# A change to a kernel

A Trainium2 kernel in Tile. Each change is traced through the code before it is run; then its result is given, and at the end why.

## The inputs

From the reference program:

~~~python
D_MODEL = 2048
BATCH = 1
SEQ = 256
DEPTH = 1
MEM_LEN = 256
HEAD_DIM = 128
H_HGRN = 6
H_FOX = 6
H_MEM = 4
W_HGRN = H_HGRN * HEAD_DIM
W_FOX = H_FOX * HEAD_DIM
W_MEM = H_MEM * HEAD_DIM
D_FF = 128 * ((8 * D_MODEL // 3 + 127) // 128)
CHUNK = 64
Q_BLOCK = 128
N_BRANCH = 3
EPS = 1e-6
IN_SIZES = (W_HGRN, W_HGRN, W_HGRN, W_HGRN,
            W_FOX, W_FOX, W_FOX, H_FOX,
            W_MEM)
IN_COLS = sum(IN_SIZES)
IN_SPLITS = tuple(int(s) for s in np.cumsum(IN_SIZES)[:-1])
kernel_name = "hybrid_hgrn2_fox_mem_macaron"
_drawn_inputs = setup_inputs
def setup_inputs(seed: int = 0) -> dict:
    key = jax.random.key(seed)
    ks = jax.random.split(key, 32)
    L = DEPTH
    def dense(k, fan_in, fan_out):
        return jax.random.normal(k, (L, fan_in, fan_out), jnp.float32) * fan_in ** -0.5
    def gain(k, n):
        return 1.0 + 0.05 * jax.random.normal(k, (L, n), jnp.float32)
    return {
        "x": jax.random.normal(ks[0], (BATCH, SEQ, D_MODEL), jnp.float32),
        "mem": jax.random.normal(ks[1], (BATCH, MEM_LEN, D_MODEL), jnp.float32),
        "ffn1_pre": gain(ks[2], D_MODEL),
        "ffn1_post": gain(ks[3], D_MODEL),
        "ffn1_wg": dense(ks[4], D_MODEL, D_FF),
        "ffn1_wu": dense(ks[5], D_MODEL, D_FF),
        "ffn1_wd": dense(ks[6], D_FF, D_MODEL),
        "mix_pre": gain(ks[7], D_MODEL),
        "mix_post": gain(ks[8], D_MODEL),
        "mem_norm": gain(ks[9], D_MODEL),
        "w_in": dense(ks[10], D_MODEL, IN_COLS),
        "hgrn_lb": 0.1 * jax.random.normal(ks[11], (DEPTH + 1, W_HGRN), jnp.float32),
        "hgrn_gnorm": gain(ks[12], W_HGRN),
        "fox_fb": 1.0 + 0.1 * jax.random.normal(ks[13], (L, H_FOX), jnp.float32),
        "w_mem_kv": dense(ks[14], D_MODEL, 2 * W_MEM),
        "w_hgrn_out": dense(ks[15], W_HGRN, D_MODEL),
        "w_fox_out": dense(ks[16], W_FOX, D_MODEL),
        "w_mem_out": dense(ks[17], W_MEM, D_MODEL),
        "w_gate": dense(ks[18], D_MODEL, N_BRANCH * D_MODEL),
        "w_o": dense(ks[19], D_MODEL, D_MODEL),
        "ffn2_pre": gain(ks[20], D_MODEL),
        "ffn2_post": gain(ks[21], D_MODEL),
        "ffn2_wg": dense(ks[22], D_MODEL, D_FF),
        "ffn2_wu": dense(ks[23], D_MODEL, D_FF),
        "ffn2_wd": dense(ks[24], D_FF, D_MODEL),
    }
def setup_inputs(seed=0):
    import zlib
    import numpy as np
    out = dict(_drawn_inputs(seed))
    spreads = {}
    factors = {'mem_norm': 8.0, 'hgrn_lb': 64.0, 'fox_fb': 192.768, 'ffn2_post': 3.498, 'hgrn_gnorm': 8.0}
    for name, (base, spread) in spreads.items():
        noise = np.random.default_rng([zlib.crc32(name.encode()), seed]).standard_normal(out[name].shape)
        drawn = base * np.exp(spread * noise) if base else spread * noise
        out[name] = __import__('jax').numpy.asarray(drawn.astype(out[name].dtype))
    for name, factor in factors.items():
        out[name] = (out[name] * factor).astype(out[name].dtype)
    return out
~~~

## The kernel

This version passes the check below.

~~~python
from contextlib import ExitStack
import numpy as np
import concourse.bass as bass
import concourse.tile as tile
from concourse import mybir
from concourse._compat import with_exitstack
F32 = mybir.dt.float32
F32R = mybir.dt.float32r
I32 = mybir.dt.int32
AF = mybir.ActivationFunctionType
ALU = mybir.AluOpType
AX = mybir.AxisListType
PSUM = bass.MemoryType.PSUM
P = 128
D = 2048
T = 256
KD = D // P
DFF = 5504
EPS = 1e-6
HD = 128
QS = float(HD) ** -0.5
W3 = 384
LEVELS = (1, 2, 4, 8, 16, 32, 64)
N_SLOT = 20
N_TMP = 7
N_RAW = 3
N_SPLIT = 6
N_ACC = 5
N_TP = 3
BIG = 6
def constants():
    ident = np.eye(P, dtype=np.float32)
    r = np.arange(P)
    causal = np.where(r[None, :] <= r[:, None], 0.0, -3.0e38).astype(np.float32)
    masks = np.zeros((P, len(LEVELS), 64), np.int32)
    for i, m in enumerate(LEVELS):
        node = np.arange(64) // m
        masks[:, i, :] = ((r[:, None] // (2 * m)) == node[None, :]) & ((r[:, None] % (2 * m)) < m)
    return {
        "c_ident": ident,
        "c_causal": causal,
        "c_masks": masks.reshape(P, len(LEVELS) * 64),
    }
@with_exitstack
def layer(ctx: ExitStack, tc: tile.TileContext, a, out: bass.AP):
    nc = tc.nc
    V, S, G, PE = nc.vector, nc.scalar, nc.gpsimd, nc.tensor
    const = ctx.enter_context(tc.tile_pool(name="const", bufs=1))
    pool = ctx.enter_context(tc.tile_pool(name="pool", bufs=2))
    psp = ctx.enter_context(tc.tile_pool(name="psp", bufs=1, space=PSUM))
    dram = ctx.enter_context(tc.tile_pool(name="dram", bufs=1, space=bass.MemoryType.DRAM))
    uid = [0]
    def nm(s):
        uid[0] += 1
        return f"{s}_{uid[0]}"
    def slot(shape, dt=F32, s="s"):
        return pool.tile(shape, dt, tag="slot", bufs=N_SLOT, name=nm(s))
    def tmp(shape, s="t"):
        return pool.tile(shape, F32, tag="tmp", bufs=N_TMP, name=nm(s))
    def small(shape, s="sm"):
        return pool.tile(shape, F32, tag="small", bufs=24, name=nm(s))
    def acc(w):
        return psp.tile([P, 512], F32, tag="acc", bufs=N_ACC, name=nm("acc"))[:, :w]
    def tp(*shape):
        n = int(np.prod(shape))
        t = psp.tile([P, 512], F32, tag="tp", bufs=N_TP, name=nm("tp"))[:, :n]
        if len(shape) == 2:
            t = t.rearrange("p (a b) -> p a b", b=shape[1])
        return t
    def f32(ap):
        return ap.bitcast(F32)
    ident = const.tile([P, P], F32, name="ident")
    S.dma_start(out=ident, in_=a["c_ident"])
    warm = const.tile([P, P], F32, name="warm")
    V.memset(warm, 0.0)
    at = {}
    def columns(rows, q):
        n_row = sum(n for _, n in rows)
        vrow = const.tile([n_row, P], F32, name=nm("vrow"))
        vec = const.tile([P, n_row], F32, name=nm("vec"))
        o = 0
        for name, n in rows:
            q.dma_start(out=vrow[o:o + n, :], in_=a[name].rearrange("l (r c) -> (l r) c", c=P))
            at[name] = (vec, o)
            o += n
        def turn():
            pv = tp(n_row)
            PE.transpose(pv, vrow, ident[:n_row, :n_row])
            V.tensor_copy(vec, pv)
        return turn
    turn_first = columns([("mem_norm", 16), ("ffn1_pre", 16)], S)
    turn_rest = columns([("mix_pre", 16), ("ffn2_pre", 16), ("hgrn_lb", 12), ("hgrn_gnorm", 6)], G)
    def col(name, i, n):
        vec, o = at[name]
        return vec[:, o + i:o + i + n]
    causal = const.tile([P, P], F32, name="causal")
    masks = const.tile([P, len(LEVELS), 64], I32, name="masks")
    fb = const.tile([6, 1], F32, name="fb")
    def rsqrt(ss, d, n=1, factor=1.0):
        v, s, r, b, q = (small([P, n]) for _ in range(5))
        V.tensor_scalar(v, ss, 1.0 / d, EPS, ALU.mult, ALU.add)
        S.activation(s, v, AF.Sqrt)
        V.reciprocal(r, s)
        if n == 1:
            V.tensor_scalar(b, r, r, v, ALU.mult, ALU.mult)
            V.tensor_scalar(b, b, -0.5, 1.5, ALU.mult, ALU.add)
            V.tensor_scalar(q, r, b, factor, ALU.mult, ALU.mult)
        else:
            V.tensor_tensor(b, r, r, ALU.mult)
            V.tensor_tensor(b, b, v, ALU.mult)
            V.tensor_scalar(b, b, -0.5, 1.5, ALU.mult, ALU.add)
            V.tensor_tensor(q, r, b, ALU.mult)
        return q
    def sumsq(src, dst):
        j = tmp([P, 512], "junk")
        S.activation(j[:, :src.shape[-1]], src, AF.Square, accum_out=dst)
    def split(hi, lo, src):
        S.activation(hi, src, AF.Copy)
        V.tensor_tensor(lo, src, f32(hi), ALU.subtract)
    def transposed(src, n):
        p = tp(n, P)
        for i in range(n):
            PE.transpose(p[:, i, :], src[:, i * P:(i + 1) * P], ident)
        return p
    def split_T(hi, lo, src, n, gain=None):
        p = transposed(src, n)
        if gain is None:
            split(hi, lo, p)
            return
        for i in range(n):
            g = gain[:, i:i + 1]
            S.activation(hi[:, i, :], p[:, i, :], AF.Copy, scale=g)
            V.scalar_tensor_tensor(lo[:, i, :], p[:, i, :], g, f32(hi[:, i, :]), ALU.mult, ALU.subtract)
    def linear(lhs, nk, chunks, evac, head=2, tail=4, by_chunk=None, before=None, kb=None):
        width = sum(w for _, _, w in chunks)
        kb = kb or max(1, 2048 // width)
        kh = max(1, 1024 // width)
        span = []
        for _, _, w in chunks:
            o = span[-1].stop if span else 0
            span.append(slice(o, o + w))
        parts = {}
        def load(k0, n):
            raw = pool.tile([P, 2048], F32, tag="raw", bufs=N_RAW, name=nm("raw"))[:, :n * width]
            raw = raw.rearrange("p (k c) -> p k c", c=width)
            off = 0
            runs = []
            for W, c, w in chunks:
                if runs and runs[-1][0] is W and runs[-1][1] + runs[-1][2] == c:
                    runs[-1][2] += w
                else:
                    runs.append([W, c, w])
            for W, c, w in runs:
                src = W[k0 * P:(k0 + n) * P, c:c + w].rearrange("(k p) c -> p k c", p=P)
                nc.sync.dma_start(out=raw[:, :, off:off + w], in_=src)
                off += w
            for j in range(0, n, kh):
                m = min(kh, n - j)
                hi = pool.tile([P, 1024], F32R, tag="whi", bufs=N_SPLIT, name=nm("whi"))[:, :m * width]
                lo = pool.tile([P, 1024], F32R, tag="wlo", bufs=N_SPLIT, name=nm("wlo"))[:, :m * width]
                hi = hi.rearrange("p (k c) -> p k c", c=width)
                lo = lo.rearrange("p (k c) -> p k c", c=width)
                split(hi, lo, raw[:, j:j + m, :])
                for i in range(m):
                    parts[k0 + j + i] = (hi[:, i, :], lo[:, i, :])
        batches = [min(head, nk)]
        while sum(batches) < nk:
            left = nk - sum(batches)
            batches.append(left if left <= tail else min(2, left - tail))
        loaded = 0
        ps = [None, None]
        k0 = 0
        for bi, nb in enumerate(batches):
            last = bi == len(batches) - 1
            if before is not None:
                before(k0)
            while loaded < k0 + nb:
                n = min(kb, nk - loaded)
                load(loaded, n)
                loaded += n
            for t in range(2):
                if bi == 0:
                    ps[t] = [acc(w) for _, _, w in chunks]
                whole = [list(range(len(chunks)))]
                for cs in ([[c] for c in whole[0]] if last and by_chunk else whole):
                    for k in range(k0, k0 + nb):
                        lh, ll = lhs(k, t)
                        wh, wl = parts[k]
                        for c in cs:
                            sl = span[c]
                            PE.matmul(ps[t][c], lh, wh[:, sl], start=(k == 0), stop=False)
                            PE.matmul(ps[t][c], lh, wl[:, sl], start=False, stop=False)
                        for c in cs:
                            PE.matmul(ps[t][c], ll, wh[:, span[c]], start=False, stop=(k == nk - 1))
                    if last and by_chunk:
                        by_chunk(t, cs[0], ps[t][cs[0]])
                if last:
                    evac(t, ps[t])
            k0 += nb
    def new_uT():
        r = []
        for t in range(2):
            h = pool.tile([P, KD, P], F32R, tag=f"uh{t}", bufs=1, name=nm("uh"))
            l = pool.tile([P, KD, P], F32R, tag=f"ul{t}", bufs=1, name=nm("ul"))
            r.append((h, l))
        return r
    def from_uT(u):
        return lambda k, t: (u[t][0][:, k, :], u[t][1][:, k, :])
    def gain_rows(g):
        t = [slot([P, 1024], F32, "gp") for _ in range(2)]
        for h in range(2):
            G.dma_start(out=t[h], in_=g[0, h * 1024:(h + 1) * 1024].partition_broadcast(P))
        return t
    def closer(y, gp, factor, resid, keep, gname, final):
        ss = [small([P, 4], "ss") for _ in range(2)]
        xr = [[slot([P, 1024], F32, "xr") for _ in range(2)] for _ in range(2)]
        for t in range(2):
            for h in range(2):
                G.dma_start(out=xr[t][h], in_=resid[t * P:(t + 1) * P, h * 1024:(h + 1) * 1024])
        u = new_uT() if final is None else None
        rstd = {}
        def part(tiles, t, c):
            return tiles[t][c // 2][:, (c % 2) * 512:(c % 2) * 512 + 512]
        def chunk(t, c, ps, partial):
            yc = part(y, t, c)
            gc = gp[c // 2][:, (c % 2) * 512:(c % 2) * 512 + 512]
            sc = ss[t][:, c:c + 1]
            if partial:
                V.tensor_tensor(yc, ps, yc, ALU.add)
                sumsq(yc, sc)
                V.tensor_tensor(yc, yc, gc, ALU.mult)
            else:
                sumsq(ps, sc)
                V.tensor_tensor(yc, ps, gc, ALU.mult)
        def post(t):
            s1 = small([P, 1])
            V.tensor_reduce(s1, ss[t], AX.X, ALU.add)
            r = rsqrt(s1, D, 1, factor)
            s2 = small([P, 4], "ss2")
            for c in range(4):
                yc = part(y, t, c)
                V.scalar_tensor_tensor(yc, yc, r, part(xr, t, c), ALU.mult, ALU.add)
                rows, cols = slice(t * P, (t + 1) * P), slice(c * 512, (c + 1) * 512)
                if final is not None:
                    nc.sync.dma_start(out=final[rows, cols], in_=yc)
                    continue
                ks = slice(4 * c, 4 * c + 4)
                split_T(u[t][0][:, ks, :], u[t][1][:, ks, :], yc, 4, col(gname, 4 * c, 4))
                sumsq(yc, s2[:, c:c + 1])
                G.dma_start(out=keep[rows, cols], in_=yc)
            if final is None:
                s3 = small([P, 1])
                V.tensor_reduce(s3, s2, AX.X, ALU.add)
                rstd[t] = rsqrt(s3, D)
        return chunk, post, u, rstd
    PARTS = [(0, 15), (15, 29), (29, 43)]
    def ffn(u, r, wg, wu, wd, gpost, resid, keep, gname, final):
        y = None
        for pi, (f0, f1) in enumerate(PARTS):
            hT = {}
            for f in range(f0, f1, 4):
                n = min(4, f1 - f)
                w = n * P
                hh = slot([P, 4, 2, P], F32R, "hh")
                hl = slot([P, 4, 2, P], F32R, "hl")
                for i in range(n):
                    hT[f + i] = (hh[:, i], hl[:, i])
                def evac(t, ps, hh=hh, hl=hl, n=n, w=w):
                    sg = tmp([P, 512], "sg")[:, :w]
                    S.activation(sg, ps[0], AF.Silu, scale=r(t))
                    h = tmp([P, 512], "h")[:, :w]
                    V.scalar_tensor_tensor(h, ps[1], r(t), sg, ALU.mult, ALU.mult)
                    split_T(hh[:, :n, t, :], hl[:, :n, t, :], h, n)
                linear(from_uT(u), KD, [(wg, f * P, w), (wu, f * P, w)], evac, head=BIG if f == 0 else 2)
            if y is None:
                y = [[slot([P, 1024], F32, "y") for _ in range(2)] for _ in range(2)]
            last = pi == len(PARTS) - 1
            if last:
                chunk, post, un, rn = closer(y, gain_rows(gpost), 0.5, resid, keep, gname, final)
            for half in range(2):
                def by_chunk(t, i, ps, half=half):
                    c = 2 * half + i
                    yc = y[t][half][:, i * 512:(i + 1) * 512]
                    if last:
                        chunk(t, c, ps, True)
                    elif pi == 0:
                        S.activation(yc, ps, AF.Copy)
                    else:
                        V.tensor_tensor(yc, ps, yc, ALU.add)
                def evac2(t, ps, half=half):
                    if last and half == 1:
                        post(t)
                closing = last and half == 1
                linear(lambda k, t: (hT[f0 + k][0][:, t, :], hT[f0 + k][1][:, t, :]), f1 - f0,
                       [(wd[f0 * P:f1 * P], half * 1024, 512), (wd[f0 * P:f1 * P], half * 1024 + 512, 512)], evac2,
                       tail=BIG if closing else 4, by_chunk=by_chunk)
        return un, rn
    W = {k: a[k][0] for k in ("ffn1_wg", "ffn1_wu", "ffn1_wd", "w_in", "w_mem_kv", "w_hgrn_out", "w_fox_out",
                              "w_mem_out", "w_gate", "w_o", "ffn2_wg", "ffn2_wu", "ffn2_wd")}
    x_in = a["x"][0]
    mem_in = a["mem"][0]
    x1 = dram.tile([T, D], F32, name="x1")
    x2 = dram.tile([T, D], F32, name="x2")
    cbuf = dram.tile([6, T], F32, name="cbuf")
    def prepare(src, c, t, gname, hi, lo, s2):
        xc = tmp([P, 512], "x0")
        nc.sync.dma_start(out=xc, in_=src[t * P:(t + 1) * P, c * 512:(c + 1) * 512])
        split_T(hi, lo, xc, 4, col(gname, 4 * c, 4))
        sumsq(xc, s2[:, c:c + 1])
    def pre_rstd(s2):
        s3 = small([P, 1])
        V.tensor_reduce(s3, s2, AX.X, ALU.add)
        r = pool.tile([P, 1], F32, tag="rstd", bufs=16, name=nm("rstd"))
        V.tensor_copy(r, rsqrt(s3, D))
        return r
    mT = [(slot([P, 4, 2, P], F32R, "mh"), slot([P, 4, 2, P], F32R, "ml")) for _ in range(4)]
    s_mem = [small([P, 4], "ss2") for _ in range(2)]
    s_x = [small([P, 4], "ss2") for _ in range(2)]
    rmem, r0 = {}, {}
    u0 = new_uT()
    mkT = slot([P, 4, T], F32, "mkT")
    mv = slot([P, 2, 512], F32, "mv")
    wp = tp(P)
    for _ in range(9):
        PE.matmul(wp, warm, warm, start=True, stop=True)
    turn_first()
    def before_kv(k):
        if k % 4 == 0:
            c = k // 4
            for t in range(2):
                prepare(mem_in, c, t, "mem_norm", mT[c][0][:, :, t, :], mT[c][1][:, :, t, :], s_mem[t])
                if c == 3:
                    rmem[t] = pre_rstd(s_mem[t])
        elif k in (6, 10):
            t = (k - 6) // 4
            for c in range(4):
                ks = slice(4 * c, 4 * c + 4)
                prepare(x_in, c, t, "ffn1_pre", u0[t][0][:, ks, :], u0[t][1][:, ks, :], s_x[t])
            r0[t] = pre_rstd(s_x[t])
    def evac_kv(t, ps):
        k = tmp([P, 512], "mk")
        S.activation(k, ps[0], AF.Copy, scale=rmem[t])
        S.activation(mv[:, t, :], ps[1], AF.Copy, scale=rmem[t])
        p = transposed(k, 4)
        V.tensor_copy(mkT[:, :, t * P:(t + 1) * P], p)
    linear(lambda k, t: (mT[k // 4][0][:, k % 4, t, :], mT[k // 4][1][:, k % 4, t, :]), KD,
           [(W["w_mem_kv"], 0, 512), (W["w_mem_kv"], 512, 512)], evac_kv, before=before_kv, kb=1)
    turn_rest()
    u1, st1 = ffn(u0, lambda t: r0[t], W["ffn1_wg"], W["ffn1_wu"], W["ffn1_wd"], a["ffn1_post"], x_in, x1,
                  "mix_pre", None)
    rm = []
    for t in range(2):
        r = pool.tile([P, 2], F32, tag="rstd", bufs=16, name=nm("rstd"))
        V.tensor_copy(r[:, 0:1], st1[t])
        V.tensor_scalar(r[:, 1:2], st1[t], QS, None, ALU.mult)
        rm.append(r)
    def rx(t):
        return rm[t][:, 0:1]
    G.dma_start(out=causal, in_=a["c_causal"])
    G.dma_start(out=masks, in_=a["c_masks"].rearrange("p (l c) -> p l c", c=64))
    G.dma_start(out=fb, in_=a["fox_fb"].rearrange("l h -> h l"))
    lb = const.tile([P, 6], F32, name="lb")
    oml = const.tile([P, 6], F32, name="oml")
    l0, l1 = col("hgrn_lb", 0, 6), col("hgrn_lb", 6, 6)
    mx, e0, e1 = small([P, 6]), small([P, 6]), small([P, 6])
    V.tensor_tensor(mx, l0, l1, ALU.max)
    V.tensor_tensor(e0, l0, mx, ALU.subtract)
    V.tensor_tensor(e1, l1, mx, ALU.subtract)
    S.activation(e0, e0, AF.Exp)
    S.activation(e1, e1, AF.Exp)
    V.tensor_tensor(e1, e1, e0, ALU.add)
    V.reciprocal(e1, e1)
    V.tensor_tensor(lb, e0, e1, ALU.mult)
    V.tensor_scalar(oml, lb, -1.0, 1.0, ALU.mult, ALU.add)
    w_in = W["w_in"]
    lu = from_uT(u1)
    oT = {}
    def proj(chunks, evac, head=2):
        linear(lu, KD, [(w_in, c, w) for c, w in chunks], evac, head=head)
    mqT = slot([P, 4, T], F32, "mqT")
    def evac_mq(t, ps):
        q = tmp([P, 512], "mq")
        S.activation(q, ps[0], AF.Copy, scale=rx(t))
        p = transposed(q, 4)
        V.tensor_copy(mqT[:, :, t * P:(t + 1) * P], p)
    proj([(5382, 512)], evac_mq, head=12)
    om = slot([P, 2, 512], F32, "om")
    for h in range(4):
        sc = tp(2, T)
        for t in range(2):
            PE.matmul(sc[:, t, :], mqT[:, h, t * P:(t + 1) * P], mkT[:, h, :], start=True, stop=True)
        m2 = small([P, 2])
        V.tensor_reduce(m2, sc, AX.X, ALU.max)
        V.tensor_scalar(m2, m2, -QS, None, ALU.mult)
        rs = small([P, 2])
        p = tmp([P, 2, T], "mp")
        for t in range(2):
            S.activation(p[:, t, :], sc[:, t, :], AF.Exp, bias=m2[:, t:t + 1], scale=QS, accum_out=rs[:, t:t + 1])
        pt = transposed(p.rearrange("p t m -> p (t m)"), 4)
        pT = tmp([P, 4, P], "mpT")
        V.tensor_copy(pT, pt)
        ov = tp(2, P)
        for t in range(2):
            for m in range(2):
                PE.matmul(ov[:, t, :], pT[:, 2 * t + m, :], mv[:, m, h * P:(h + 1) * P], start=(m == 0), stop=(m == 1))
        V.reciprocal(rs, rs)
        V.tensor_tensor(om[:, :, h * P:(h + 1) * P], ov, rs.unsqueeze(2).broadcast_to([P, 2, P]), ALU.mult)
    omh, oml_ = slot([P, 4, 2, P], F32R, "omh"), slot([P, 4, 2, P], F32R, "oml")
    for t in range(2):
        split_T(omh[:, :, t, :], oml_[:, :, t, :], om[:, t, :], 4)
    for i in range(4):
        oT["mem", i] = (omh[:, i], oml_[:, i])
    def hgrn(half):
        c0 = half * W3
        h0 = 3 * half
        q = slot([P, 3, T], F32, "hq")
        g = slot([P, 3, T], F32, "hg")
        k = slot([P, 3, T], F32, "hk")
        sf = slot([P, 3, T], F32, "hS")
        v = slot([P, 2, W3], F32, "hv")
        og = slot([P, 2, W3], F32, "hog")
        def silu(dst, ps, t):
            s = tmp([P, 512], "sig")[:, :W3]
            S.activation(s, ps, AF.Sigmoid, scale=rx(t))
            V.scalar_tensor_tensor(dst, ps, rx(t), s, ALU.mult, ALU.mult)
        def evac_qf(t, ps):
            ts = slice(t * P, (t + 1) * P)
            qt = tmp([P, 512], "qt")[:, :W3]
            silu(qt, ps[0], t)
            ft = tmp([P, 512], "ft")[:, :W3]
            S.activation(ft, ps[1], AF.Sigmoid, scale=rx(t))
            p = transposed(qt, 3)
            S.activation(q[:, :, ts], p, AF.Copy)
            p = transposed(ft, 3)
            for i in range(3):
                V.tensor_scalar(g[:, i, ts], p[:, i, :], oml[:, h0 + i:h0 + i + 1], lb[:, h0 + i:h0 + i + 1],
                                ALU.mult, ALU.add)
        def evac_vo(t, ps):
            S.activation(v[:, t, :], ps[0], AF.Copy, scale=rx(t))
            silu(og[:, t, :], ps[1], t)
        proj([(c0, W3), (768 + c0, W3)], evac_qf)
        proj([(1536 + c0, W3), (2304 + c0, W3)], evac_vo)
        V.tensor_scalar(k, g, -1.0, 1.0, ALU.mult, ALU.add)
        V.memset(sf, 1.0)
        A = slot([P, 3, 2, P], F32, "hA")
        for j in range(2):
            js = slice(j * P, (j + 1) * P)
            dg = tp(3, P)
            for i in range(3):
                PE.matmul(dg[:, i, :], k[:, i, js], q[:, i, js], start=True, stop=True)
            V.tensor_tensor(A[:, :, j, :], dg, ident.unsqueeze(1).broadcast_to([P, 3, P]), ALU.mult)
        Aoff = tmp([P, 3, P], "Aoff")
        for li, m in enumerate((*LEVELS, P)):
            nb = P // m
            gv = g.rearrange("p h (n r) -> p (h n) r", r=2 * m)
            sv = sf.rearrange("p h (n r) -> p (h n) r", r=2 * m)
            qv = q.rearrange("p h (n r) -> p (h n) r", r=2 * m)
            Q = tmp([P, 3, P], "hQ")
            V.tensor_tensor(Q.rearrange("p h (n r) -> p (h n) r", r=m), qv[:, :, m:], gv[:, :, m:], ALU.mult)
            if m == 1:
                K = k
            else:
                K = slot([P, 3, T], F32, "hK")
                if m < P:
                    V.tensor_tensor(K, k, sf, ALU.mult)
                else:
                    V.tensor_tensor(K[:, :, :P], k[:, :, :P], sf[:, :, :P], ALU.mult)
            if m == P:
                of = tp(3, P)
                for i in range(3):
                    PE.matmul(of[:, i, :], K[:, i, :P], Q[:, i, :], start=True, stop=True)
                V.tensor_copy(Aoff, of)
                break
            L = tp(6, 64)
            for i in range(3):
                for j in range(2):
                    PE.matmul(L[:, 2 * i + j, :], K[:, i, j * P:(j + 1) * P], Q[:, i, j * 64:(j + 1) * 64],
                              start=True, stop=True)
            Av = A.rearrange("p h j (n r) -> p (h j) n r", r=2 * m)[:, :, :, m:]
            Lv = L.rearrange("p b (n r) -> p b n r", r=m)
            Mv = masks[:, li, :].rearrange("p (n r) -> p n r", r=m).unsqueeze(1).broadcast_to([P, 6, 64 // m, m])
            V.copy_predicated(Av, Mv, Lv)
            shape = [P, 3 * nb, m]
            V.tensor_tensor(sv[:, :, :m], sv[:, :, :m], gv[:, :, 2 * m - 1:].broadcast_to(shape), ALU.mult)
            V.tensor_tensor(gv[:, :, m:], gv[:, :, m:], gv[:, :, m - 1:m].broadcast_to(shape), ALU.mult)
        oh, ol = slot([P, 3, 2, P], F32R, "ohh"), slot([P, 3, 2, P], F32R, "ohl")
        for t in range(2):
            op = tp(3, P)
            for i in range(3):
                vs = slice(i * P, (i + 1) * P)
                if t == 0:
                    PE.matmul(op[:, i, :], A[:, i, 0, :], v[:, 0, vs], start=True, stop=True)
                else:
                    PE.matmul(op[:, i, :], Aoff[:, i, :], v[:, 0, vs], start=True, stop=False)
                    PE.matmul(op[:, i, :], A[:, i, 1, :], v[:, 1, vs], start=False, stop=True)
            sq = tmp([P, 3, P], "osq")
            S.activation(sq, op, AF.Square)
            s3 = small([P, 3])
            V.tensor_reduce(s3, sq, AX.X, ALU.add)
            r3 = rsqrt(s3, HD, 3)
            on = tmp([P, 3, P], "on")
            V.tensor_tensor(on, op, r3.unsqueeze(2).broadcast_to([P, 3, P]), ALU.mult)
            on = on.rearrange("p h c -> p (h c)")
            V.tensor_tensor(on, on, og[:, t, :], ALU.mult)
            split_T(oh[:, :, t, :], ol[:, :, t, :], on, 3, col("hgrn_gnorm", h0, 3))
        for i in range(3):
            oT["hgrn", h0 + i] = (oh[:, i], ol[:, i])
    hgrn(0)
    hgrn(1)
    fv = [slot([P, 2, W3], F32, "fv") for _ in range(2)]
    fx = slot([P, 4, T], F32, "fx")[:6]
    fy = slot([P, 4, T], F32, "fy")[:6]
    zT, ones6 = fy[:, 0], fy[:, 1]
    V.memset(ones6, 1.0)
    def evac_fv(t, ps):
        S.activation(fv[0][:, t, :], ps[0], AF.Copy, scale=rx(t))
        S.activation(fv[1][:, t, :], ps[1][:, :W3], AF.Copy, scale=rx(t))
        z = small([P, 6], "ff")
        V.tensor_scalar(z, ps[1][:, W3:], rx(t), None, ALU.mult)
        p = tp(P)
        PE.transpose(p[:6, :], z, ident)
        V.tensor_scalar(zT[:, t * P:(t + 1) * P], p[:6, :], fb, None, ALU.add)
    proj([(4608, W3), (4992, W3 + 6)], evac_fv)
    w1, w2, w3, w4 = (fx[:, i] for i in range(4))
    cc = fy[:, 2]
    V.scalar_tensor_tensor(w1, zT, -1.0, zT, ALU.mult, ALU.max)
    S.activation(w1, w1, AF.Exp, scale=-1.0)
    V.tensor_scalar(w2, w1, 1.0, None, ALU.add)
    S.activation(w3, w2, AF.Ln)
    V.tensor_scalar(w4, w2, -1.0, None, ALU.add)
    V.tensor_tensor(w4, w1, w4, ALU.subtract)
    V.reciprocal(w2, w2)
    V.tensor_tensor(w4, w4, w2, ALU.mult)
    V.tensor_tensor(w3, w3, w4, ALU.add)
    V.scalar_tensor_tensor(w3, zT, 0.0, w3, ALU.min, ALU.subtract)
    V.tensor_tensor_scan(cc, ones6, w3, 0.0, ALU.mult, ALU.add)
    cT = const.tile([P, 2, 6], F32, name="cT")
    for t in range(2):
        p = tp(6)
        PE.transpose(p, cc[:, t * P:(t + 1) * P], ident[:6, :6])
        V.tensor_copy(cT[:, t, :], p)
    V.tensor_scalar(w1, cc, -1.0, None, ALU.mult)
    G.dma_start(out=cbuf, in_=w1)
    def fox(half):
        c0 = half * W3
        h0 = 3 * half
        qT = slot([P, 3, T], F32, "fqT")
        kT = slot([P, 3, T], F32, "fkT")
        def evac_qk(t, ps):
            for dst, p, r in ((qT, ps[0], rm[t][:, 1:2]), (kT, ps[1], rx(t))):
                s = tmp([P, 512], "fqk")[:, :W3]
                S.activation(s, p, AF.Copy, scale=r)
                p3 = transposed(s, 3)
                V.tensor_copy(dst[:, :, t * P:(t + 1) * P], p3)
        proj([(3072 + c0, W3), (3840 + c0, W3)], evac_qk)
        of = slot([P, 2, W3], F32, "of")
        for i in range(3):
            h = h0 + i
            B = tmp([P, 3, P], "B")
            G.dma_start(out=B[:, 0, :], in_=cbuf[h, 0:P].partition_broadcast(P))
            G.dma_start(out=B[:, 1:3, :], in_=cbuf[h, :].rearrange("(b c) -> b c", c=P).partition_broadcast(P))
            Bd = B[:, ::2, :]
            V.tensor_tensor(Bd, Bd, causal.unsqueeze(1).broadcast_to([P, 2, P]), ALU.add)
            sc = tp(3, P)
            sc = sc.rearrange("p a b -> p (a b)")
            B = B.rearrange("p a b -> p (a b)")
            PE.matmul(sc[:, :P], qT[:, i, :P], kT[:, i, :P], start=True, stop=True)
            PE.matmul(sc[:, P:], qT[:, i, P:], kT[:, i, :], start=True, stop=True)
            sm = tmp([P, W3], "fs")
            nmx, rs = small([P, 2]), small([P, 2])
            for t, sl in ((0, slice(0, P)), (1, slice(P, W3))):
                V.scalar_tensor_tensor(sm[:, sl], sc[:, sl], cT[:, t, h:h + 1], B[:, sl], ALU.add, ALU.add)
                V.tensor_reduce(nmx[:, t:t + 1], sm[:, sl], AX.X, ALU.max, negate=True)
                S.activation(sm[:, sl], sm[:, sl], AF.Exp, bias=nmx[:, t:t + 1], accum_out=rs[:, t:t + 1])
            pt = transposed(sm, 3)
            pT = tmp([P, 3, P], "fpT")
            V.tensor_copy(pT, pt)
            ov = tp(2, P)
            vs = slice(i * P, (i + 1) * P)
            PE.matmul(ov[:, 0, :], pT[:, 0, :], fv[half][:, 0, vs], start=True, stop=True)
            PE.matmul(ov[:, 1, :], pT[:, 1, :], fv[half][:, 0, vs], start=True, stop=False)
            PE.matmul(ov[:, 1, :], pT[:, 2, :], fv[half][:, 1, vs], start=False, stop=True)
            V.reciprocal(rs, rs)
            V.tensor_tensor(of[:, :, vs], ov, rs.unsqueeze(2).broadcast_to([P, 2, P]), ALU.mult)
        fh, fl = slot([P, 3, 2, P], F32R, "ofh"), slot([P, 3, 2, P], F32R, "ofl")
        for t in range(2):
            split_T(fh[:, :, t, :], fl[:, :, t, :], of[:, t, :], 3)
        for i in range(3):
            oT["fox", h0 + i] = (fh[:, i], fl[:, i])
    fox(0)
    fox(1)
    branches = [("mem", 2, 4, W["w_mem_out"]), ("hgrn", 0, 6, W["w_hgrn_out"]), ("fox", 1, 6, W["w_fox_out"])]
    eT = {}
    for half in range(2):
        merged = []
        gates = {}
        def gate(b):
            gt = [slot([P, 1024], F32, "gate") for _ in range(2)]
            gates[b] = gt
            def evac(t, ps):
                for i in range(2):
                    S.activation(gt[t][:, i * 512:(i + 1) * 512], ps[i], AF.Sigmoid, scale=rx(t))
            c = b * D + half * 1024
            linear(lu, KD, [(W["w_gate"], c, 512), (W["w_gate"], c + 512, 512)], evac)
        def branch(n, name, b, nk, w):
            if n == 0:
                merged.extend(slot([P, 1024], F32, "merged") for _ in range(2))
            if n == 2:
                for t in range(2):
                    eT[half, t] = (slot([P, 8, P], F32R, "eh"), slot([P, 8, P], F32R, "el"))
            def evac(t, ps):
                for i in range(2):
                    sl = slice(i * 512, (i + 1) * 512)
                    mc = merged[t][:, sl]
                    if n == 0:
                        V.tensor_tensor(mc, ps[i], gates[b][t][:, sl], ALU.mult)
                    else:
                        x = tmp([P, 512], "gm")
                        V.tensor_tensor(x, ps[i], gates[b][t][:, sl], ALU.mult)
                        V.tensor_tensor(mc, mc, x, ALU.add)
                    if n == 2:
                        h, l = eT[half, t]
                        split_T(h[:, 4 * i:4 * i + 4, :], l[:, 4 * i:4 * i + 4, :], mc, 4)
            linear(lambda k, t: (oT[name, k][0][:, t, :], oT[name, k][1][:, t, :]), nk,
                   [(w, half * 1024, 512), (w, half * 1024 + 512, 512)], evac)
        if half == 0:
            for name, b, nk, w in branches:
                gate(b)
            for n, (name, b, nk, w) in enumerate(branches):
                branch(n, name, b, nk, w)
        else:
            for n, (name, b, nk, w) in enumerate(branches):
                gate(b)
                branch(n, name, b, nk, w)
    y = [[slot([P, 1024], F32, "ym") for _ in range(2)] for _ in range(2)]
    chunk, post, u2, st2 = closer(y, gain_rows(a["mix_post"]), 1.0, x1, x2, "ffn2_pre", None)
    for half in range(2):
        def evac_o(t, ps, half=half):
            if half == 1:
                post(t)
        linear(lambda k, t: (eT[k // 8, t][0][:, k % 8, :], eT[k // 8, t][1][:, k % 8, :]), KD,
               [(W["w_o"], half * 1024, 512), (W["w_o"], half * 1024 + 512, 512)], evac_o,
               tail=BIG if half else 4, by_chunk=lambda t, i, ps, half=half: chunk(t, 2 * half + i, ps, False))
    r2 = []
    for t in range(2):
        r = pool.tile([P, 1], F32, tag="rstd", bufs=16, name=nm("rstd"))
        V.tensor_copy(r, st2[t])
        r2.append(r)
    ffn(u2, lambda t: r2[t], W["ffn2_wg"], W["ffn2_wu"], W["ffn2_wd"], a["ffn2_post"], x2, None, None, out)
_INS = ["x", "mem", "ffn1_pre", "ffn1_post", "ffn1_wg", "ffn1_wu", "ffn1_wd", "mix_pre", "mix_post", "mem_norm", "w_in",
        "hgrn_lb", "hgrn_gnorm", "fox_fb", "w_mem_kv", "w_hgrn_out", "w_fox_out", "w_mem_out", "w_gate", "w_o",
        "ffn2_pre", "ffn2_post", "ffn2_wg", "ffn2_wu", "ffn2_wd"]
def kernel(**inputs):
    import concourse.bacc as _bacc
    from concourse.bass_utils import run_bass_kernel_spmd as _run
    nc = _bacc.Bacc("TRN2", target_bir_lowering=False, num_devices=1)
    arrays, aps = {}, {}
    given = {n: np.ascontiguousarray(inputs[n]) for n in _INS}
    given.update(constants())
    for name, v in given.items():
        arrays[f"in_{name}_dram"] = v
        aps[name] = nc.dram_tensor(f"in_{name}_dram", v.shape, mybir.dt.from_np(v.dtype), kind="ExternalInput").ap()
    out = nc.dram_tensor("out_0_dram", (1, T, D), F32, kind="ExternalOutput").ap()
    with tile.TileContext(nc) as tc:
        layer(tc, aps, out[0])
    r = _run(nc, [arrays], core_ids=[0])
    return r.results[0]["out_0_dram"]
~~~

## The check

Each version is built for the chip and then run in the instruction-level simulator with its race detector on. The run must end, and the outputs must be finite and agree with the reference within bounds. A version can fail by a data race, a semaphore race, a deadlock, NaN or inf, wrong values, a read of memory that it has not written, or a refusal by the build. The simulator fills memory that was never written with NaN and refuses most reads of bytes that still belong to an earlier tile. Tile gives a tile its slot at its first write; tiles of one tag take their slots in the order in which the code first writes them, while other ready work may be reordered; a deadlock over slots is found when the kernel is built.

## Change 1, to the kernel above

~~~diff
--- before.py
+++ after.py
@@ -21,7 +21,7 @@
 QS = float(HD) ** -0.5
 W3 = 384
 LEVELS = (1, 2, 4, 8, 16, 32, 64)
-N_SLOT = 20
+N_SLOT = 21
 N_TMP = 7
 N_RAW = 3
 N_SPLIT = 6
@@ -71,7 +71,7 @@
         return ap.bitcast(F32)
     ident = const.tile([P, P], F32, name="ident")
     S.dma_start(out=ident, in_=a["c_ident"])
-    warm = const.tile([P, P], F32, name="warm")
+    warm = tmp([P, P], "warm")
     V.memset(warm, 0.0)
     at = {}
     def columns(rows, q):
@@ -88,18 +88,22 @@
             PE.transpose(pv, vrow, ident[:n_row, :n_row])
             V.tensor_copy(vec, pv)
         return turn
-    turn_first = columns([("mem_norm", 16), ("ffn1_pre", 16)], S)
-    turn_rest = columns([("mix_pre", 16), ("ffn2_pre", 16), ("hgrn_lb", 12), ("hgrn_gnorm", 6)], G)
+    turn_first = columns([("ffn1_pre", 16)], S)
+    turn_rest = columns([("mem_norm", 16), ("mix_pre", 16), ("ffn2_pre", 16), ("hgrn_lb", 12), ("hgrn_gnorm", 6)], G)
     def col(name, i, n):
         vec, o = at[name]
         return vec[:, o + i:o + i + n]
     causal = const.tile([P, P], F32, name="causal")
     masks = const.tile([P, len(LEVELS), 64], I32, name="masks")
     fb = const.tile([6, 1], F32, name="fb")
-    def rsqrt(ss, d, n=1, factor=1.0):
+    def rsqrt(ss, d, n=1, factor=1.0, rest=None):
         v, s, r, b, q = (small([P, n]) for _ in range(5))
-        V.tensor_scalar(v, ss, 1.0 / d, EPS, ALU.mult, ALU.add)
-        S.activation(s, v, AF.Sqrt)
+        if rest is None:
+            V.tensor_scalar(v, ss, 1.0 / d, EPS, ALU.mult, ALU.add)
+            S.activation(s, v, AF.Sqrt)
+        else:
+            S.activation(s, ss, AF.Sqrt, bias=rest, scale=1.0 / d)
+            V.tensor_scalar(v, ss, 1.0 / d, rest, ALU.mult, ALU.add)
         V.reciprocal(r, s)
         if n == 1:
             V.tensor_scalar(b, r, r, v, ALU.mult, ALU.mult)
@@ -211,12 +215,15 @@
         for h in range(2):
             G.dma_start(out=t[h], in_=g[0, h * 1024:(h + 1) * 1024].partition_broadcast(P))
         return t
-    def closer(y, gp, factor, resid, keep, gname, final):
+    def closer(y, gp, factor, resid, keep, gname, final, ahead):
         ss = [small([P, 4], "ss") for _ in range(2)]
-        xr = [[slot([P, 1024], F32, "xr") for _ in range(2)] for _ in range(2)]
-        for t in range(2):
-            for h in range(2):
-                G.dma_start(out=xr[t][h], in_=resid[t * P:(t + 1) * P, h * 1024:(h + 1) * 1024])
+        rest = [small([P, 1], "rest") for _ in range(2)]
+        xr = None
+        if ahead:
+            xr = [[slot([P, 1024], F32, "xr") for _ in range(2)] for _ in range(2)]
+            for t in range(2):
+                for h in range(2):
+                    G.dma_start(out=xr[t][h], in_=resid[t * P:(t + 1) * P, h * 1024:(h + 1) * 1024])
         u = new_uT() if final is None else None
         rstd = {}
         def part(tiles, t, c):
@@ -232,15 +239,27 @@
             else:
                 sumsq(ps, sc)
                 V.tensor_tensor(yc, ps, gc, ALU.mult)
+            if c == 2:
+                V.tensor_reduce(rest[t], ss[t][:, :3], AX.X, ALU.add)
+                V.tensor_scalar(rest[t], rest[t], 1.0 / D, EPS, ALU.mult, ALU.add)
+                j = small([P, 1])
+                S.activation(j, rest[t], AF.Sqrt)
         def post(t):
-            s1 = small([P, 1])
-            V.tensor_reduce(s1, ss[t], AX.X, ALU.add)
-            r = rsqrt(s1, D, 1, factor)
+            r = rsqrt(ss[t][:, 3:4], D, 1, factor, rest[t])
             s2 = small([P, 4], "ss2")
             for c in range(4):
                 yc = part(y, t, c)
-                V.scalar_tensor_tensor(yc, yc, r, part(xr, t, c), ALU.mult, ALU.add)
                 rows, cols = slice(t * P, (t + 1) * P), slice(c * 512, (c + 1) * 512)
+                if ahead:
+                    xc = part(xr, t, c)
+                else:
+                    xc = tmp([P, 512], "xr")
+                    G.dma_start(out=xc, in_=resid[rows, cols])
+                if final is not None and c == 3:
+                    S.activation(yc, yc, AF.Copy, scale=r)
+                    G.tensor_tensor(yc, yc, xc, ALU.add)
+                else:
+                    V.scalar_tensor_tensor(yc, yc, r, xc, ALU.mult, ALU.add)
                 if final is not None:
                     nc.sync.dma_start(out=final[rows, cols], in_=yc)
                     continue
@@ -253,8 +272,8 @@
                 V.tensor_reduce(s3, s2, AX.X, ALU.add)
                 rstd[t] = rsqrt(s3, D)
         return chunk, post, u, rstd
-    PARTS = [(0, 15), (15, 29), (29, 43)]
-    def ffn(u, r, wg, wu, wd, gpost, resid, keep, gname, final):
+    PARTS = [(0, 16), (16, 32), (32, 43)]
+    def ffn(u, r, wg, wu, wd, gpost, resid, keep, gname, final, ahead, before_first=None, before_close=None):
         y = None
         for pi, (f0, f1) in enumerate(PARTS):
             hT = {}
@@ -271,12 +290,14 @@
                     h = tmp([P, 512], "h")[:, :w]
                     V.scalar_tensor_tensor(h, ps[1], r(t), sg, ALU.mult, ALU.mult)
                     split_T(hh[:, :n, t, :], hl[:, :n, t, :], h, n)
-                linear(from_uT(u), KD, [(wg, f * P, w), (wu, f * P, w)], evac, head=BIG if f == 0 else 2)
+                linear(from_uT(u), KD, [(wg, f * P, w), (wu, f * P, w)], evac,
+                       head=BIG if f == 0 and not before_first else 2, before=before_first if f == 0 else None,
+                       kb=1 if f == 0 and before_first else None)
             if y is None:
                 y = [[slot([P, 1024], F32, "y") for _ in range(2)] for _ in range(2)]
             last = pi == len(PARTS) - 1
             if last:
-                chunk, post, un, rn = closer(y, gain_rows(gpost), 0.5, resid, keep, gname, final)
+                chunk, post, un, rn = closer(y, gain_rows(gpost), 0.5, resid, keep, gname, final, ahead)
             for half in range(2):
                 def by_chunk(t, i, ps, half=half):
                     c = 2 * half + i
@@ -293,7 +314,8 @@
                 closing = last and half == 1
                 linear(lambda k, t: (hT[f0 + k][0][:, t, :], hT[f0 + k][1][:, t, :]), f1 - f0,
                        [(wd[f0 * P:f1 * P], half * 1024, 512), (wd[f0 * P:f1 * P], half * 1024 + 512, 512)], evac2,
-                       tail=BIG if closing else 4, by_chunk=by_chunk)
+                       tail=BIG if closing and ahead else 4, by_chunk=by_chunk,
+                       before=before_close if closing else None)
         return un, rn
     W = {k: a[k][0] for k in ("ffn1_wg", "ffn1_wu", "ffn1_wd", "w_in", "w_mem_kv", "w_hgrn_out", "w_fox_out",
                               "w_mem_out", "w_gate", "w_o", "ffn2_wg", "ffn2_wu", "ffn2_wd")}
@@ -313,30 +335,39 @@
         r = pool.tile([P, 1], F32, tag="rstd", bufs=16, name=nm("rstd"))
         V.tensor_copy(r, rsqrt(s3, D))
         return r
-    mT = [(slot([P, 4, 2, P], F32R, "mh"), slot([P, 4, 2, P], F32R, "ml")) for _ in range(4)]
-    s_mem = [small([P, 4], "ss2") for _ in range(2)]
     s_x = [small([P, 4], "ss2") for _ in range(2)]
-    rmem, r0 = {}, {}
+    r0 = {}
     u0 = new_uT()
-    mkT = slot([P, 4, T], F32, "mkT")
-    mv = slot([P, 2, 512], F32, "mv")
     wp = tp(P)
     for _ in range(9):
         PE.matmul(wp, warm, warm, start=True, stop=True)
     turn_first()
-    def before_kv(k):
+    def before_first(k):
         if k % 4 == 0:
             c = k // 4
+            ks = slice(4 * c, 4 * c + 4)
+            for t in range(2):
+                prepare(x_in, c, t, "ffn1_pre", u0[t][0][:, ks, :], u0[t][1][:, ks, :], s_x[t])
+                if c == 3:
+                    r0[t] = pre_rstd(s_x[t])
+    mT = []
+    s_mem = []
+    rmem = {}
+    def before_close(k):
+        if not mT:
+            turn_rest()
+            mT.extend((slot([P, 4, 2, P], F32R, "mh"), slot([P, 4, 2, P], F32R, "ml")) for _ in range(4))
+            s_mem.extend(small([P, 4], "ss2") for _ in range(2))
+        if k % 2 == 0 and k < 8:
+            c = k // 2
             for t in range(2):
                 prepare(mem_in, c, t, "mem_norm", mT[c][0][:, :, t, :], mT[c][1][:, :, t, :], s_mem[t])
                 if c == 3:
                     rmem[t] = pre_rstd(s_mem[t])
-        elif k in (6, 10):
-            t = (k - 6) // 4
-            for c in range(4):
-                ks = slice(4 * c, 4 * c + 4)
-                prepare(x_in, c, t, "ffn1_pre", u0[t][0][:, ks, :], u0[t][1][:, ks, :], s_x[t])
-            r0[t] = pre_rstd(s_x[t])
+    u1, st1 = ffn(u0, lambda t: r0[t], W["ffn1_wg"], W["ffn1_wu"], W["ffn1_wd"], a["ffn1_post"], x_in, x1,
+                  "mix_pre", None, False, before_first, before_close)
+    mkT = slot([P, 4, T], F32, "mkT")
+    mv = slot([P, 2, 512], F32, "mv")
     def evac_kv(t, ps):
         k = tmp([P, 512], "mk")
         S.activation(k, ps[0], AF.Copy, scale=rmem[t])
@@ -344,10 +375,7 @@
         p = transposed(k, 4)
         V.tensor_copy(mkT[:, :, t * P:(t + 1) * P], p)
     linear(lambda k, t: (mT[k // 4][0][:, k % 4, t, :], mT[k // 4][1][:, k % 4, t, :]), KD,
-           [(W["w_mem_kv"], 0, 512), (W["w_mem_kv"], 512, 512)], evac_kv, before=before_kv, kb=1)
-    turn_rest()
-    u1, st1 = ffn(u0, lambda t: r0[t], W["ffn1_wg"], W["ffn1_wu"], W["ffn1_wd"], a["ffn1_post"], x_in, x1,
-                  "mix_pre", None)
+           [(W["w_mem_kv"], 0, 512), (W["w_mem_kv"], 512, 512)], evac_kv)
     rm = []
     for t in range(2):
         r = pool.tile([P, 2], F32, tag="rstd", bufs=16, name=nm("rstd"))
@@ -383,7 +411,7 @@
         S.activation(q, ps[0], AF.Copy, scale=rx(t))
         p = transposed(q, 4)
         V.tensor_copy(mqT[:, :, t * P:(t + 1) * P], p)
-    proj([(5382, 512)], evac_mq, head=12)
+    proj([(5382, 512)], evac_mq)
     om = slot([P, 2, 512], F32, "om")
     for h in range(4):
         sc = tp(2, T)
@@ -633,7 +661,7 @@
                 gate(b)
                 branch(n, name, b, nk, w)
     y = [[slot([P, 1024], F32, "ym") for _ in range(2)] for _ in range(2)]
-    chunk, post, u2, st2 = closer(y, gain_rows(a["mix_post"]), 1.0, x1, x2, "ffn2_pre", None)
+    chunk, post, u2, st2 = closer(y, gain_rows(a["mix_post"]), 1.0, x1, x2, "ffn2_pre", None, True)
     for half in range(2):
         def evac_o(t, ps, half=half):
             if half == 1:
@@ -646,7 +674,7 @@
         r = pool.tile([P, 1], F32, tag="rstd", bufs=16, name=nm("rstd"))
         V.tensor_copy(r, st2[t])
         r2.append(r)
-    ffn(u2, lambda t: r2[t], W["ffn2_wg"], W["ffn2_wu"], W["ffn2_wd"], a["ffn2_post"], x2, None, None, out)
+    ffn(u2, lambda t: r2[t], W["ffn2_wg"], W["ffn2_wu"], W["ffn2_wd"], a["ffn2_post"], x2, None, None, out, True)
 _INS = ["x", "mem", "ffn1_pre", "ffn1_post", "ffn1_wg", "ffn1_wu", "ffn1_wd", "mix_pre", "mix_post", "mem_norm", "w_in",
         "hgrn_lb", "hgrn_gnorm", "fox_fb", "w_mem_kv", "w_hgrn_out", "w_fox_out", "w_mem_out", "w_gate", "w_o",
         "ffn2_pre", "ffn2_post", "ffn2_wg", "ffn2_wu", "ffn2_wd"]
~~~

### Trace

1. The diff, in order.
- `N_SLOT` 20 to 21: tag "slot" gains 4 KiB per partition.
- `warm` moves from the const pool to tag "tmp".
- `mem_norm` moves to the second `columns` group, which becomes 66 rows; the first keeps 16.
- `rsqrt` gains `rest`.
- `closer` gains `ahead` and `rest` tiles, partial sums at c == 2, a tmp residual when not ahead, and a ScalarE/GpSimd ending for the last output chunk.
- `PARTS` becomes 16/16/11. `ffn` gains `before_first` and `before_close`; tail and kb change.
- The memory K/V projection moves behind ffn1; `mT` is filled inside ffn1's closing `linear`.
- The mq projection loses `head=12`.

2. Does SBUF still hold everything? Bytes per partition, tiles padded to 32:
- slot 21×4096 = 86016; tmp 7×2048 = 14336; raw 3×8192 = 24576.
- whi and wlo 2×6×4096 = 49152; four uh/ul tiles of 8192 = 32768.
- small 24×32 = 768; rstd 16×32 = 512. These pools give 208128.
- const: ident 512, two vrow 1024, vec 64 and 66×4 = 264 padded to 288, causal 512, masks 1792, fb/lb/oml 96, cT 64, which is 4352.

The total is 212480. The Trainium skill's SBUF page gives 224 KiB minus 16 KiB of scratch, about 208 KiB = 212992. It fits with at most 512 bytes left, the size of the `warm` tile that left const. Small builder constants would have to exceed 512 bytes to break it; no printed line shows that.

3. `warm = tmp([P, P])`: `V.memset(warm, 0.0)` writes all 128 columns before the nine matmuls read them. It is released after them, and nothing else holds it.

4. Are gain columns written before use? `turn_first()` fills `ffn1_pre` before `before_first(0)`. `mem_norm` and `mix_pre` need `turn_rest()`, called at the first `before_close`, guarded by `if not mT`. It stands ahead of `prepare(mem_in, ...)` and of `post`, which uses `mix_pre`. The transpose takes 66 rows with `ident[:66,:66]`, output 66 fp32 columns in one bank. `hgrn_lb` is read later still.

5. `before_first` trips: nk = 16, head 2, tail 4 gives batches 2,2,2,2,2,2,4, so k0 = 0,2,4,6,8,10,12. Those divisible by 4 are 0,4,8,12, so c = 0,1,2,3. Chunk c covers k = 4c to 4c+3, and each is prepared before its batch; batch k0=2 reads k=2,3 of c=0. At k0=12 `r0[t]` is set for both t, before `evac` calls `r(t)`. The `f == 0` test limits it to one linear, and ffn2 passes none.

6. `before_close` trips: nk = 43−32 = 11 and `ahead` is False, so tail is 4. Batches: 2, then left 9 gives 2, left 7 gives 2, left 5 gives min(2,1) = 1, left 4 gives 4. k0 = 0,2,4,6,7. The test `k % 2 == 0 and k < 8` takes 0,2,4,6, so all four c are prepared and `rmem` is set at 6. An odd start at 6 would have dropped c=3; it does not occur.

7. Do slots run out in ffn1's closing? Held together: y 4, hT for f = 32,36,40 with two each 6, gp 2, mT 8, total 20 of 21. xr takes none since `ahead` is False. `mkT` and `mv` are first written in `evac_kv`, after hT, gp and y can be released. Transition from part 0 to 1: 8 + 4 + 8 = 20. Part 1 to 2: 8 + 4 + 6 = 18. ffn2's end: 4 + 6 + 2 + 4 = 16. Mix closer: eT 8, y 4, gp 2, xr 4 = 18. Each of these counts fits in the 21 slots.

8. Split tiles: ffn2's closing has tail 6: 2,2,1,6. k0 = 5 keeps k = 5..10, six whi and six wlo, equal to `N_SPLIT`. The load starting at 4 brought 4 and 5; k=4 is consumed in the earlier batch. ffn1 keeps 7..10. With `kb=1`, one k is loaded per raw tile, shape [P,1,1024]. The mq projection at width 512 loads four k as two pair tiles; head 2 needs fewer held tiles than 12.

9. PSUM: closing takes four acc tiles of five, and the previous half's are released by its evacuation. `prepare` and `turn_rest` take tp tiles one at a time, each copied out by ScalarE or VectorE. Tile orders bank use between engines.

10. `new_uT()` in ffn1's closer reuses tags uh0.. with bufs=1. The first write is in `post`; the last reader of u0 is the f=40 linear, before the closing. It waits only on earlier work.

11. Is `rest` complete when read? At c == 2, `sumsq` has just been traced for column 2, and half 0 wrote columns 0 and 1. `V.tensor_reduce(rest[t], ss[t][:, :3], ...)` reads three written columns. In `post`, `ss[t][:, 3:4]` is written by chunk 3. ScalarE computes sqrt(scale·x + bias), here ss3/D + (ss0+ss1+ss2)/D + EPS; v is the same value through mult then add. EPS enters once. The mix closer also reaches c == 2 via `chunk(t, 2 * half + i, ...)`. The scratch `j` is written and unread, holding nothing.

12. Non-ahead residual: `xc = tmp(...)` is filled by a GpSimd-queue DMA from `x_in`, same rows and columns as the old xr part, and read by one instruction. Tmp use is short-lived: x0, junk, xr; none waits while seven are held. x1 is stored with the same slices.

13. Final c == 3: `S.activation(yc, yc, AF.Copy, scale=r)` then `G.tensor_tensor(yc, yc, xc, ALU.add)`. Both operands are in SBUF, which GpSimd may access; r already carries 0.5. Tile orders ScalarE, GpSimd and the output DMA through yc. The value is y·r + x as before.

14. Lifetimes in "small": ss 2, rest 2, s_mem 2, s2, rsqrt's five and `st1` 2 across the kv linear stay below 24. "rstd" uses eight of 16. `st1` is copied after kv and still held. The kv linear reads mT for k//4 = 0..3, all written; `rmem` is set.

15. Weighing: no ordering, index or value fault was found. The riskiest new load is the eight mT slots in ffn1's closing, closed by 20 ≤ 21. The residual risk is the SBUF margin of at most 512 bytes. The forecast is a pass.

Verdict before the run: it passes the check (chance of passing: 85 in 100).

### Result

The version passed the check.

## Why change 1 passed

A near version read memory that it had not written, or went out of bounds:

~~~text
RuntimeError: Attempt to read data for sbuf tensor vec_3_71 (id: 9) accessed memory that's uninitialized
~~~

From that version to this one:

~~~diff
--- before.py
+++ after.py
@@ -342,4 +342,5 @@
     for _ in range(9):
         PE.matmul(wp, warm, warm, start=True, stop=True)
+    turn_first()
     def before_first(k):
         if k % 4 == 0:
@@ -348,6 +349,4 @@
             for t in range(2):
                 prepare(x_in, c, t, "ffn1_pre", u0[t][0][:, ks, :], u0[t][1][:, ks, :], s_x[t])
-                if c == 0 and t == 0:
-                    turn_first()
                 if c == 3:
                     r0[t] = pre_rstd(s_x[t])
~~~

The easiest break was the new `before_first`, which reads gain columns as soon as k is 0. `prepare(x_in, 0, 0, "ffn1_pre", ...)` goes through `split_T` to `S.activation(hi[:, i, :], p[:, i, :], AF.Copy, scale=g)`, where `g` is a column of `vec`. Only `V.tensor_copy(vec, pv)` inside `turn_first` writes that tile. Here `turn_first()` stands before the `ffn` call that runs `before_first`, so the write precedes every read in code order.

The near version called it only after the first `prepare`, under `if c == 0 and t == 0:`. Counting `nm` calls gives `warm_1`, `vrow_2`, `vec_3`, so `vec_3_71` in "accessed memory that's uninitialized" is likely the 16-column `ffn1_pre` tile. Its first reader was traced ahead of its writer. Tile tracks dependencies on accesses already traced, so it cannot make a read wait for a write traced later.

The second column group follows the same rule. `before_close` calls `turn_rest()` before its first `prepare(mem_in, ...)` and before `post` uses `mix_pre`. The rule comes from the code and the message. The slot peak in ffn1's closing is 4 + 6 + 2 + 8 = 20 of 21.

On a chip. No chip run of this version is shown, and a pass in the simulator leaves that open.

The trace in hindsight. The forecast was right. Step 4 decided it: `turn_first()` before `before_first(0)`, and `turn_rest()` ahead of the `mem_norm` and `mix_pre` reads. The recount agrees: 208128 + 4352 = 212480 bytes, 512 below 212992; `before_first` fires at 0, 4, 8, 12; `before_close` starts batches at 0, 2, 4, 6, 7; ffn2's closing runs 2, 2, 1, 6. The result settles step 2's open doubt about constants the builder might add, since the build accepted the kernel. Step 12's "none waits while seven are held" was asserted without a count of tmp holders; the build found no deadlock there. Step 14's "small" tally was likewise only summed loosely, and the pass agrees with it.

To carry over. When a change moves work into a callback or moves a one-time setup call, check that the setup's write is traced before the callback's first read of that tile on its first trip, since Tile does not order a read behind a write traced later.
